# A change to a kernel

A Trainium2 kernel in raw Bass. Each change is traced through the code before it is run; then its result is given, and at the end why.

## The inputs

From the reference program:

~~~python
D_MODEL = 1024
BATCH = 1
SEQ = 512
DEPTH = 1
W_A = 512
A_GROUPS = 8
A_CONV = 3
W_B = 1024
LRU_HEADS = 8
LRU_HEAD_DIM = W_B // LRU_HEADS
B_CONV = 4
LRU_C = 8.0
W_C = 512
POOL_WINDOWS = (2, 4, 8, 16)
POOL_GROUPS = len(POOL_WINDOWS)
POOL_GROUP_DIM = W_C // POOL_GROUPS
N_BRANCH = 3
SPLITS = [W_A, 2 * W_A, 3 * W_A, 3 * W_A + W_B, 3 * W_A + 2 * W_B,
          3 * W_A + 2 * W_B + W_C, 3 * W_A + 2 * W_B + W_C + D_MODEL,
          3 * W_A + 2 * W_B + W_C + 2 * D_MODEL]
IN_COLS = 3 * W_A + 2 * W_B + W_C + N_BRANCH * D_MODEL
N_GROUPS = 4
EXPERTS_PER_GROUP = 4
N_EXPERTS = N_GROUPS * EXPERTS_PER_GROUP
TOP_K = 2
D_EXPERT = 512
EPS = 1e-6
kernel_name = "hybrid_conv_lru_pool_hmoe"
_drawn_inputs = setup_inputs
def setup_inputs(seed: int = 0) -> dict:
    key = jax.random.key(seed)
    ks = jax.random.split(key, 32)
    def nrm(k, shape, scale):
        return jax.random.normal(k, shape, jnp.float32) * scale
    L, D = DEPTH, D_MODEL
    u = jax.random.uniform(ks[12], (L, W_B), jnp.float32, minval=0.9, maxval=0.999)
    sig = u ** (1.0 / LRU_C)
    lam = jnp.log(sig) - jnp.log1p(-sig)
    return {
        "x": nrm(ks[0], (BATCH, SEQ, D), 1.0),
        "norm1_g": 1.0 + nrm(ks[1], (L, D), 0.02),
        "w_in": nrm(ks[2], (L, D, IN_COLS), D ** -0.5),
        "conv_a_w": nrm(ks[3], (L, A_CONV, W_A), A_CONV ** -0.5),
        "w_a_out": nrm(ks[4], (L, W_A, D), W_A ** -0.5),
        "conv_b_w": nrm(ks[5], (L, B_CONV, W_B), B_CONV ** -0.5),
        "conv_b_b": nrm(ks[6], (L, W_B), 0.01),
        "lru_wa": nrm(ks[7], (L, LRU_HEADS, LRU_HEAD_DIM, LRU_HEAD_DIM), LRU_HEAD_DIM ** -0.5),
        "lru_ba": nrm(ks[8], (L, LRU_HEADS, LRU_HEAD_DIM), 0.01),
        "lru_wx": nrm(ks[9], (L, LRU_HEADS, LRU_HEAD_DIM, LRU_HEAD_DIM), LRU_HEAD_DIM ** -0.5),
        "lru_bx": nrm(ks[10], (L, LRU_HEADS, LRU_HEAD_DIM), 0.01),
        "lru_lambda": lam,
        "w_b_out": nrm(ks[11], (L, W_B, D), W_B ** -0.5),
        "pool_w": nrm(ks[13], (L, POOL_GROUPS, POOL_GROUP_DIM, POOL_GROUP_DIM), POOL_GROUP_DIM ** -0.5),
        "pool_scale": 1.0 + nrm(ks[14], (L, W_C), 0.02),
        "w_c_out": nrm(ks[15], (L, W_C, D), W_C ** -0.5),
        "w_o": nrm(ks[16], (L, D, D), D ** -0.5),
        "norm2_g": 1.0 + nrm(ks[17], (L, D), 0.02),
        "router_grp_w": nrm(ks[18], (L, D, N_GROUPS), D ** -0.5),
        "router_grp_b": nrm(ks[19], (L, N_GROUPS), 0.01),
        "router_exp_w": nrm(ks[20], (L, D, N_EXPERTS), D ** -0.5),
        "router_exp_b": nrm(ks[21], (L, N_EXPERTS), 0.01),
        "moe_w1": nrm(ks[22], (L, N_EXPERTS, D, D_EXPERT), D ** -0.5),
        "moe_w3": nrm(ks[23], (L, N_EXPERTS, D, D_EXPERT), D ** -0.5),
        "moe_w2": nrm(ks[24], (L, N_EXPERTS, D_EXPERT, D), D_EXPERT ** -0.5),
        "final_g": 1.0 + nrm(ks[25], (D,), 0.02),
    }
def setup_inputs(seed=0):
    import zlib
    import numpy as np
    out = dict(_drawn_inputs(seed))
    spreads = {}
    factors = {'lru_ba': 64.0,
     'lru_bx': 64.0,
     'pool_scale': 10.815,
     'router_grp_b': 19.173,
     'router_exp_b': 35.441,
     'final_g': 7.87,
     'conv_b_b': 4.33,
     'norm2_g': 3.691}
    for name, (base, spread) in spreads.items():
        noise = np.random.default_rng([zlib.crc32(name.encode()), seed]).standard_normal(out[name].shape)
        drawn = base * np.exp(spread * noise) if base else spread * noise
        out[name] = __import__('jax').numpy.asarray(drawn.astype(out[name].dtype))
    for name, factor in factors.items():
        out[name] = (out[name] * factor).astype(out[name].dtype)
    return out
~~~

## The kernel

This version passes the check below. Parts that the changes do not touch are left out, as marked.

~~~python
from contextlib import ExitStack
import concourse.bass as bass
from concourse import mybir
P = 128
SEQ, D = 512, 1024
TT = SEQ // P
KD = D // P
NE, NG, EPG = 16, 4, 4
DE = 512
N = 512
RAW_SLOTS = 6
SUB_SLOTS = 4
EXTRAS = 7
SLOTS = (NE + EXTRAS) * P
WINDOWS = (2, 4, 8, 16)
BIG = 1.0e30
EPS = 1e-6
F32, F32R = mybir.dt.float32, mybir.dt.float32r
F16, I32, U32 = mybir.dt.float16, mybir.dt.int32, mybir.dt.uint32
ALU = mybir.AluOpType
ACT = mybir.ActivationFunctionType
AX_X = mybir.AxisListType.X
MUL, ADD, SUB = ALU.mult, ALU.add, ALU.subtract
JOBS = [
# ... lines 25 to 31 left out
NJ = len(JOBS)
TITLES = []
# ... lines 34 to 36 left out
JOB = {t: i for i, t in enumerate(TITLES)}
SUBS, CHUNK_OF_JOB = [], []
# ... lines 39 to 44 left out
MIX_CHUNKS, MIX_SUBS = _c, len(SUBS)
SUBS_BEFORE = [sum(1 for s in SUBS if s[0] < j) for j in range(NJ + 1)]
assert MIX_SUBS == SUBS_BEFORE[NJ]
ROWS = {}
# ... lines 49 to 53 left out
NROWS = _r
def trunk(nc, x, norm1_g, w_in, conv_a_w, w_a_out, conv_b_w, conv_b_b, lru_wa, lru_ba, lru_wx,
# ... lines 56 to 59 left out
    def chunks_of(w):
        return w.rearrange("(c k p) (m n) -> c m p k n", p=P, k=4, n=N)
# ... lines 62 to 65 left out
    y_dram = nc.dram_tensor("expert_rows", (SLOTS, D), F32, kind="Internal").ap()
    y_blocks = y_dram.rearrange("(b p) d -> b p d", p=P)
    with ExitStack() as ctx:
        def sb(name, shape, dt=F32):
            return ctx.enter_context(nc.sbuf_tensor(name, shape, dt))
        def sem(name):
            return ctx.enter_context(nc.semaphore(name))
        ps = ctx.enter_context(nc.psum_tensor("ps", [P, 8, N], F32))
# ... lines 74 to 118 left out
        y_out = flat["tc"][:, 0:D]
        y_last = flat["td"][:, 0:D]
# ... lines 121 to 125 left out
        hid_t_hi, hid_t_lo = h_hi[:, 0:4, 2 * P:3 * P], h_lo[:, 0:4, 2 * P:3 * P]
# ... lines 127 to 133 left out
        def s(name):
            if name not in named:
                named[name] = sem(name)
            return named[name]
# ... lines 138 to 141 left out
        def act_reads(j):
            return sum(reader[k] in ("act", "both") for k, _, _ in JOBS[:j + 1])
        def dve_reads(j):
            return sum(reader[k] in ("dve", "both") for k, _, _ in JOBS[:j + 1])
        def wait_job(engine, j):
            kind, arg, _ = JOBS[j]
            if kind[:5] == "lru_r":
                engine.wait_ge(s("lru_r_done"), arg + 1)
            else:
                engine.wait_ge(sub_used, SUBS_BEFORE[j + 1])
        def half_bank(h):
            return ps[:, 4 + 2 * h:6 + 2 * h, :].rearrange("p a (k s) -> p (a k) s", s=2 * P)
        def half_of(tokens, h):
            return tokens[:, 4 * h:4 * h + 4, 0:2 * P]
        def gate_of(g):
            return tb if g == 5 else sg
        def bank(j, q):
            return 4 * (j % 2) + q
        def col(name, i):
            r = ROWS[name] + i
            return cols[:, r:r + 1]
        def mix_sub(i):
            j, c, half, _ = SUBS[i]
            t = raw[:, c % RAW_SLOTS, 2 * half:2 * half + 2, :]
            if JOBS[j][0] == "pool":
                return raw[:, c % RAW_SLOTS, 0:1, :], 1
            return t, 2
        ROW_PARAMS = (("conv_b_w", conv_b_w, 32), ("norm1_g", norm1_g, 8), ("conv_a_w", conv_a_w, 12),
                      ("pool_scale", pool_scale, 4), ("conv_b_b", conv_b_b, 8), ("lru_ba", lru_ba, 8),
                      ("lru_bx", lru_bx, 8), ("lru_lambda", lru_lambda, 8))
        def load_rows(engine, params, arrived):
            for name, w, k in params:
                src = w if len(w.shape) == 2 else w.rearrange("l a c -> l (a c)")
                engine.dma_start(rows[ROWS[name]:ROWS[name] + k, :],
                                 src.rearrange("l (r c) -> (l r) c", c=P)).then_inc(s(arrived), 16)
        block = ctx.enter_context(nc.Block())
        def body_base(e):
            return (MIX_CHUNKS, MIX_SUBS, 0) if isinstance(e, int) and e == 0 else (MIX_CHUNKS + 4, MIX_SUBS + 8, e - 1)
        XTRA_BASE = (MIX_CHUNKS + 6 * NE, MIX_SUBS + 12 * NE)
        @block.sync
        def _(sp):
            def load(c0, turn, dst, src, subs_before):
                slot = c0 % RAW_SLOTS
                if subs_before is not None:
                    sp.wait_ge(lo_made, subs_before)
                sp.dma_start(dst, src).then_inc(raw_in[slot], 16)
            def chunk_end(c):
                if c < MIX_CHUNKS:
                    return sum(1 for q in SUBS if q[1] <= c)
                return MIX_SUBS + 2 * (c - MIX_CHUNKS + 1)
            for t in range(TT):
                sp.dma_start(m_rows[:, t, :], x_rows[t]).then_inc(s(f"x_in{t}"), 16)
            for j, (kind, arg, n) in enumerate(JOBS):
                for i in range((n + 1) // 2):
                    c = CHUNK_OF_JOB[j] + i
                    slot = c % RAW_SLOTS
                    free = chunk_end(c - RAW_SLOTS) if c >= RAW_SLOTS else None
                    if c == 1:
                        sp.wait_ge(s("rows_in"), 4 * 16)
                        sp.wait_ge(s("more_rows_in"), 4 * 16)
                    dst = raw[:, slot, :, :]
                    if kind in ("lru_r0", "lru_r1"):
                        h = slice(4 * arg, 4 * arg + 4)
                        if free is not None:
                            sp.wait_ge(lo_made, free)
                        for a, w in enumerate((lru_wa, lru_wx)):
                            sp.dma_start(raw[:, slot, a, :].rearrange("p (h j) -> p h j", j=P),
                                         w[0, h].rearrange("h i j -> i h j")).then_inc(s(f"lru_in{arg}"), 16)
                        sp.sem_inc(raw_in[slot], 16)
                        continue
                    if kind == "pool":
                        if free is not None:
                            sp.wait_ge(lo_made, free)
                        sp.dma_start(raw[:, slot, 0, :].rearrange("p (h j) -> p h j", j=P),
                                     pool_w[0].rearrange("h i j -> i h j")).then_inc(raw_in[slot], 16)
                        continue
                    if kind in ("a_out", "b_out", "c_out"):
                        src = {"a_out": w_a_c, "b_out": w_b_c, "c_out": w_c_c}[kind][i, arg]
                    elif kind == "w_o":
                        src = w_o_c[i, arg]
                    else:
                        src = w_in_c[i, arg // N]
                    load(c, 0, dst, src, free)
            def expert_chunk(c0, turn, src):
                load(c0, turn, raw[:, c0 % RAW_SLOTS, :, :], src,
                     12 * turn + chunk_end(c0 - RAW_SLOTS))
            for i, w in enumerate((w1_c, w1_c, w3_c, w3_c)):
                expert_chunk(MIX_CHUNKS + i, 0, w[0, i % 2])
            def body(e, last=False):
                c0 = MIX_CHUNKS + 4
                turn = e - 1
                if not last:
                    for i, w in enumerate((w1_c, w1_c, w3_c, w3_c)):
                        expert_chunk(c0 + i, turn, w[e, i % 2])
                for i in range(2):
                    expert_chunk(c0 + (i if last else 4 + i), turn, w2_c[e - 1, i])
            with sp.Fori(1, NE) as e:
                body(e)
            body(NE, last=True)
            sp.wait_ge(s("extras_known"), 1)
            n_extra = sp.value_load(xtra_i[0:1, 8:9], min_val=0, max_val=EXTRAS)
            with sp.If(n_extra > 0):
                with sp.Fori(0, EXTRAS) as j:
                    with sp.If(n_extra > j):
                        e = sp.value_load(xtra_i[0:1, bass.ds(j, 1)], min_val=0, max_val=NE - 1)
                        c0 = XTRA_BASE[0]
                        for i, w in enumerate((w1_c, w1_c, w3_c, w3_c, w2_c, w2_c)):
                            expert_chunk(c0 + i, j, w[e, i % 2])
            for t in range(TT):
                sp.wait_ge(s("final_rows"), t + 1)
                sp.dma_start(out_rows[t], y_got[t][0]).then_inc(s(f"stored{t}"), 16)
            for t in range(TT):
                sp.wait_ge(s(f"stored{t}"), 16)
        @block.gpsimd
        def _(pool):
# ... lines 257 to 295 left out
            pool.wait_ge(s("gated"), 24)
            pool.dma_start(norm2_row, norm2_g.partition_broadcast(P)).then_inc(s("norm_rows"), 16)
            pool.dma_start(final_row, final_g.rearrange("(l d) -> l d", l=1).partition_broadcast(P)).then_inc(s("norm_rows"), 16)
            pool.wait_ge(s("m_split"), 2)
            pool.dma_start(m_rows, x_rows.rearrange("t p d -> p t d")).then_inc(s("x_again"), 16)
            def carry_waits(n):
                if not (isinstance(n, int) and n == 0):
                    pool.wait_ge(s("ticks"), n)
                nc.gpsimd.tensor_tensor(tick[:, :], ones16[:, 0:1], ones16[:, 0:1], MUL).then_inc(s("ticks"), 1)
            def store(b, tick_no, rows_of=None):
                pool.wait_ge(s("y_left"), b + 1)
                pool.wait_ge(s("y_right"), b + 1)
                carry_waits(tick_no)
                pool.dma_start(y_blocks[b], y_out if rows_of is None else rows_of).then_inc(s("y_stored"), 16)
            store(0, 0)
            with pool.Fori(1, NE - 1) as e:
                store(e, e)
            def fetch(k, source):
                for t in range(TT):
                    nc.gpsimd.indirect_dma_start(out=y_got[t][k], out_offset=None, in_=source,
                                                 in_offset=bass.IndirectOffsetOnAxis(ap=pos_i[:, k, t:t + 1], axis=0)
                                                 ).then_inc(s(f"y_got{t}{k}"), 16)
            pool.wait_ge(s("extras_known"), 1)
            n_extra = pool.value_load(xtra_i[0:1, 8:9], min_val=0, max_val=EXTRAS)
            with pool.If(n_extra < 1):
                pool.wait_ge(lo_made, MIX_SUBS + 12 * NE)
                pool.wait_ge(s("y_stored"), 16 * (NE - 1))
                fetch(0, y_dram[0:(NE - 1) * P, :])
            store(NE - 1, NE - 1, y_last)
            pool.wait_ge(s("y_stored"), 16 * NE)
            with pool.If(n_extra > 0):
                with pool.Fori(0, EXTRAS) as j:
                    with pool.If(n_extra > j):
                        store(NE + j, NE + j)
                        pool.wait_ge(s("y_stored"), 16 * (NE + 1 + j))
                fetch(0, y_dram[:, :])
            fetch(1, y_dram[:, :])
        @block.scalar
        def _(act):
            made = [0]
            def hi_sub(dst_slot, src, cols_n):
                nc.scalar.activation(w_hi[:, dst_slot, 0:cols_n, :], src, ACT.Copy).then_inc(hi_made, 1)
            def split_next():
                i = made[0]
                j, c, half, _ = SUBS[i]
                if JOBS[j][0].startswith("lru"):
                    act.wait_ge(s(f"lru_in{JOBS[j][1]}"), 32)
                act.wait_ge(raw_in[c % RAW_SLOTS], 16 * (c // RAW_SLOTS + 1))
                if i >= SUB_SLOTS:
                    act.wait_ge(sub_used, i - SUB_SLOTS + 1)
                t, n = mix_sub(i)
                hi_sub(i % SUB_SLOTS, t, n)
                made[0] += 1
            def split_to(j):
                while made[0] < SUBS_BEFORE[min(j + 1, NJ)]:
                    split_next()
            def more(j):
                if made[0] < SUBS_BEFORE[min(j + 3, NJ)]:
                    split_next()
            def moe_hi(i0, turn, c0, k):
                c = c0 + k // 2
                act.wait_ge(raw_in[c % RAW_SLOTS], 16 * (turn + c // RAW_SLOTS + 1))
                act.wait_ge(sub_used, 12 * turn + (i0 + k - SUB_SLOTS + 1))
                hi_sub((i0 + k) % SUB_SLOTS, raw[:, c % RAW_SLOTS, 2 * (k % 2):2 * (k % 2) + 2, :], 2)
            act.wait_ge(s("eps_made"), 1)
            nc.scalar.activation(stat[:, 5, 0:1], eps_col[:, :], ACT.Sqrt).then_inc(s("table_in"), 1)
# ... lines 362 to 382 left out
            def hi_of(src, name_in, name_out, y0, src_wait=None):
                for q in range(4):
                    act.wait_ge(s(name_in), q + 1)
                    nc.scalar.activation(y_hi[:, y0 + q, :], src[:, q, :], ACT.Copy).then_inc(s(name_out), 1)
            for j, (kind, arg, n) in enumerate(JOBS):
                title = TITLES[j]
                split_to(j + 1)
                if kind == "a_c":
                    wait_job(act, j)
                    for q in range(4):
                        ins = nc.scalar.activation(tb[:, q, :], ps[:, bank(j, q), :], ACT.Copy).then_inc(s("a_c"), 1)
                    act.wait_ge(s("a_c"), 4)
                    act.sem_inc(act_read, 1)
                elif kind == "a_b":
                    hi_of(ta, "y_a", "y_a_hi", 0)
                elif kind == "c_u":
                    wait_job(act, j)
                    act.wait_ge(s("a_u"), 4)
                    for q in range(4):
                        nc.scalar.activation(tb[:, q, :], ps[:, bank(j, q), :], ACT.Copy).then_inc(s("c_u"), 1)
                    act.wait_ge(s("c_u"), 4)
                    act.sem_inc(act_read, 1)
# ... lines 405 to 484 left out
                elif kind == "b_out":
                    wait_job(act, JOB["gate5"])
                    for q in range(4):
                        act.wait_ge(s("m_sum"), 4 * arg + q + 1)
                        nc.scalar.activation(h_hi[:, 4 * arg + q, :], mt[:, 4 * arg + q, :], ACT.Copy).then_inc(s("m_hi"), 1)
            def root_of(t):
                act.wait_ge(s("x_mid"), t + 1)
                if t:
                    act.wait_ge(s("sq2"), t)
                nc.scalar.activation(flat["ta"][:, 0:D], m_rows[:, t, :], ACT.Square,
                                     accum_out=stat[:, 0, t:t + 1]).then_inc(s("sq2"), 1)
                act.wait_ge(s("ms2"), t + 1)
                nc.scalar.activation(stat[:, 2, t:t + 1], stat[:, 1, t:t + 1], ACT.Sqrt).then_inc(s("root2"), 1)
            def copy_h2_t(t):
                act.wait_ge(s("h2_turned"), t + 1)
                if t >= 2:
                    act.wait_ge(s("logits"), t - 1)
                b0 = bank(JOB["w_o0"], 2 * (t % 2))
                nc.scalar.activation(h2_t[t % 2].rearrange("p k s -> p (k s)"),
                                     ps[:, b0:b0 + 2, :].rearrange("p a b -> p (a b)"), ACT.Copy).then_inc(s("h2_t"), 1)
            def h2_hi(t):
                act.wait_ge(s("h2"), t + 1)
                nc.scalar.activation(rows_hi[:, t, :], h2_nat[t % 2], ACT.Copy).then_inc(s("h2_hi"), 1)
            c0, i0 = MIX_CHUNKS, MIX_SUBS
            root_of(0)
            root_of(1)
# ... lines 511 to 520 left out
            for k in range(4):
                moe_hi(i0, 0, c0, k)
            act.wait_ge(s("soft_in"), 1)
            nc.scalar.activation(rt[:, 14, :, 0:NG], rt[:, 13, :, 0:NG], ACT.Exp).then_inc(s("soft_exp"), 1)
            nc.scalar.activation(r1[:, 6, :], r1[:, 5, :], ACT.Exp).then_inc(s("soft_exp"), 1)
            def sel_hi(n, h, used=None):
                act.wait_ge(s("sel_got"), n + 1)
                if used is not None:
                    act.wait_ge(sub_used, used)
                nc.scalar.activation(half_of(h_hi, h), half_bank(h), ACT.Copy).then_inc(s("sel_hi"), 1)
            def silu_of(b, i, turn, first=False):
                act.wait_ge(sub_used, 12 * turn + (i + 4))
                if not first:
                    act.wait_ge(s("hid"), b)
                nc.scalar.activation(silu, ps[:, 0, :], ACT.Silu).then_inc(s("silu"), 1)
            def hid_hi(b):
                act.wait_ge(s("hid_turned"), b + 1)
                nc.scalar.activation(hid_t_hi, ps[:, 1, :].rearrange("p (k s) -> p k s", s=P),
                                     ACT.Copy).then_inc(s("hid_hi"), 1)
            def y_half(b, subs, turn, first=False):
                act.wait_ge(sub_used, 12 * turn + subs)
                if not first:
                    act.wait_ge(s("y_stored"), 16 * b)
                nc.scalar.activation(y_out[:, 0:N], ps[:, 2, :], ACT.Copy).then_inc(s("y_left"), 1)
            sel_hi(0, 0)
            sel_hi(1, 1)
            for k in range(4, 8):
                moe_hi(i0, 0, c0, k)
            silu_of(0, i0, 0, first=True)
            c1, i1 = MIX_CHUNKS + 4, MIX_SUBS + 8
            for k in range(4):
                moe_hi(i1, 0, c1, k)
            def body(e, odd, more_to_come=True, first=False, last=False):
                turn = e - 1
                hid_hi(e - 1)
                for k in range(4, 8):
                    moe_hi(i1, turn, c1, k)
                silu_of(e, i1, turn)
                for k in range(8, 12):
                    moe_hi(i1, turn, c1, k)
                for k in range(4):
                    if more_to_come and odd and k == 0:
                        sel_hi(e + 1, 0, 12 * turn + (i1 + 8))
                    elif more_to_come and odd and k == 1:
                        sel_hi(e + 2, 1)
                    if last and k == 3:
                        hid_hi(e)
                    moe_hi(i1, e, c1, k)
                y_half(e - 1, i1 + 12, turn, first)
            body(1, True, first=True)
            with act.Fori(2, NE - 2, 2) as e:
                body(e, False)
                body(e + 1, True)
            body(NE - 2, False)
            body(NE - 1, True, more_to_come=False, last=True)
            act.wait_ge(sub_used, 12 * (NE - 1) + (i1 + 4))
            for half, name in enumerate(("y_left", "y_right")):
                nc.scalar.activation(y_last[:, half * N:(half + 1) * N], ps[:, 2 + half, :], ACT.Copy).then_inc(s(name), 1)
            act.wait_ge(s("extras_known"), 1)
            n_extra = act.value_load(xtra_i[0:1, 8:9], min_val=0, max_val=EXTRAS)
            with act.If(n_extra > 0):
                with act.Fori(0, EXTRAS) as j:
                    with act.If(n_extra > j):
                        b = NE + j
                        cx, ix = XTRA_BASE
                        sel_hi(NE + 2 * j, 0)
                        sel_hi(NE + 2 * j + 1, 1)
                        for k in range(8):
                            moe_hi(ix, j, cx, k)
                        silu_of(b, ix, j)
                        for k in range(8, 12):
                            moe_hi(ix, j, cx, k)
                        hid_hi(b)
                        y_half(b, ix + 12, j)
            act.wait_ge(s("table_in"), 1)
            nc.scalar.activation(stat[:, 5, 0:1], eps_col[:, :], ACT.Sqrt).then_inc(s("table_in"), 1)
            for t in range(TT):
                act.wait_ge(s("merged"), t + 1)
                if t:
                    act.wait_ge(s("sq3"), t)
                nc.scalar.activation(flat["tb"][:, 0:D], m_rows[:, t, :], ACT.Square,
                                     accum_out=stat[:, 4, t:t + 1]).then_inc(s("sq3"), 1)
                act.wait_ge(s("sq3"), t + 1)
# ... lines 604 to 606 left out
        def _(dve):
            made = [0]
            steps = [0]
            V = nc.vector
            def link(ins):
                steps[0] += 1
                ins.then_inc(s("dve_step"), 1)
                dve.wait_ge(s("dve_step"), steps[0])
            def lo_sub(slot, src, n):
                V.tensor_tensor(w_lo[:, slot, 0:n, :], src, w_hi[:, slot, 0:n, :], SUB).then_inc(lo_made, 1)
            def split_next():
                i = made[0]
                dve.wait_ge(hi_made, i + 1)
                t, n = mix_sub(i)
                lo_sub(i % SUB_SLOTS, t, n)
                made[0] += 1
            def split_to(j):
                while made[0] < SUBS_BEFORE[min(j + 1, NJ)]:
                    split_next()
            def more(j):
                if made[0] < SUBS_BEFORE[min(j + 3, NJ)]:
                    split_next()
            def moe_lo(i0, turn, c0, k):
                dve.wait_ge(hi_made, 12 * turn + (i0 + k + 1))
                c = c0 + k // 2
                lo_sub((i0 + k) % SUB_SLOTS, raw[:, c % RAW_SLOTS, 2 * (k % 2):2 * (k % 2) + 2, :], 2)
            def square(t):
                dve.wait_ge(s(f"x_in{t}"), 16)
                V.tensor_tensor_reduce(out=flat["tb"][:, t // 2 * D:(t // 2 + 1) * D], in0=m_rows[:, t, :], in1=m_rows[:, t, :],
                                       scale=1.0, scalar=0.0, op0=MUL, op1=ADD,
                                       accum_out=stat[:, 0, t:t + 1]).then_inc(s(f"sq1_{t}"), 1)
            def scale(t):
                dve.wait_ge(s("root1"), t + 1)
                link(V.reciprocal(stat[:, 3, t:t + 1], stat[:, 2, t:t + 1]))
                V.tensor_scalar(m_rows[:, t, :], m_rows[:, t, :], stat[:, 3, t:t + 1], None, MUL).then_inc(s("x_scaled"), 1)
# ... lines 642 to 657 left out
            dve.wait_ge(s("iotas"), 10)
            for g, w in enumerate(WINDOWS):
                link(V.tensor_scalar(inv_cnt[:, g, :], inv_cnt[:, g, :], float(w), None, ALU.min))
            link(V.reciprocal(inv_cnt[:, :, :], inv_cnt[:, :, :]))
# ... lines 662 to 676 left out
            def lo_of(src, name_hi, name_out, y0):
                for q in range(4):
                    dve.wait_ge(s(name_hi), q + 1)
                    V.tensor_tensor(y_lo[:, y0 + q, :], src[:, q, :], y_hi[:, y0 + q, :], SUB).then_inc(s(name_out), 1)
            for j, (kind, arg, n) in enumerate(JOBS):
# ... lines 682 to 761 left out
                elif kind in ("b_x0", "b_x1"):
                    g = arg // N - 3
                    wait_job(dve, j)
                    for tap in (1, 2, 3):
                        for q in range(4):
# ... lines 767 to 771 left out
                            ins = V.scalar_tensor_tensor(out=ta[:, q, tap:], in0=ps[:, bank(j, q), 0:SEQ - tap],
                                                         scalar=col("conv_b_w", (3 - tap) * KD + c), in1=ta[:, q, tap:],
                                                         op0=MUL, op1=ADD)
                            ins.then_inc(s(f"x_b{g}") if tap == 3 else s(f"x_b{g}_sum"), 1)
                    dve.wait_ge(s(f"x_b{g}"), 4)
                    dve.sem_inc(dve_read, 1)
                    lo_of(ta, f"x_b{g}_hi", f"x_b{g}_lo", 4 * g)
                elif kind in ("lru_i0", "lru_i1"):
                    g = arg
                    for q in range(4):
                        dve.wait_ge(s(f"i{g}"), q + 1)
                        V.tensor_tensor(tc[:, q, :], tc[:, q, :], ta[:, q, :], MUL).then_inc(s(f"ix{g}"), 1)
                    more(j)
                    for q in range(4):
                        dve.wait_ge(s(f"t{g}"), q + 1)
                        dve.wait_ge(s(f"ix{g}"), q + 1)
                        link(V.tensor_scalar(ta[:, q, :], td[:, q, :], 1.0, None, ADD))
                        link(V.reciprocal(ta[:, q, :], ta[:, q, :]))
# ... lines 790 to 812 left out
            def h2_lo(t):
                dve.wait_ge(s("h2_hi"), t + 1)
                V.tensor_tensor(rows_lo[:, t, :], h2_nat[t % 2], rows_hi[:, t, :], SUB).then_inc(s("h2_lo"), 1)
# ... lines 816 to 846 left out
            def wide(v, n):
                return v.unsqueeze(2).to_broadcast([P, TT, n])
# ... lines 849 to 873 left out
            def slots(b, halves):
                if halves is not None:
                    dve.wait_ge(s("sel_got"), halves)
                V.tensor_tensor(one_hot.rearrange("p t (c s) -> p t c s", s=P),
                                slot_iota[:, :].unsqueeze(1).unsqueeze(1).to_broadcast([P, TT, 2, P]),
                                slot_tab[:, bass.ds(b, 2), :].rearrange("p c t -> p t c").unsqueeze(3).to_broadcast([P, TT, 2, P]),
                                ALU.is_equal).then_inc(s("slots"), 1)
            slots(0, None)
            link(V.tensor_scalar(cnt[:, 1, :], count, float(P), None, ALU.is_gt))
            for k in range(2, 4):
                moe_lo(i0, 0, c0, k)
            for k in (2, 3):
                link(V.scalar_tensor_tensor(out=cnt[:, 1, :], in0=count, scalar=float(k * P), in1=cnt[:, 1, :],
# ... lines 887 to 899 left out
            def sel_lo(n, h):
                dve.wait_ge(s("sel_hi"), n + 1)
                V.tensor_tensor(half_of(h_lo, h), half_bank(h), half_of(h_hi, h), SUB).then_inc(s("sel_lo"), 1)
            def hid_of(b, i, turn, first=False):
                dve.wait_ge(sub_used, 12 * turn + (i + 8))
                dve.wait_ge(s("silu"), b + 1)
                if not first:
                    dve.wait_ge(s("hid_turned"), b)
                V.tensor_tensor(hid, ps[:, 1, :], silu, MUL).then_inc(s("hid"), 1)
            def hid_lo(b):
                dve.wait_ge(s("hid_hi"), b + 1)
                V.tensor_tensor(hid_t_lo, ps[:, 1, :].rearrange("p (k s) -> p k s", s=P), hid_t_hi, SUB).then_inc(s("hid_lo"), 1)
            def y_half(b, subs, turn, first=False):
                dve.wait_ge(sub_used, 12 * turn + subs)
                if not first:
                    dve.wait_ge(s("y_stored"), 16 * b)
                V.tensor_copy(y_out[:, N:D], ps[:, 3, :]).then_inc(s("y_right"), 1)
            link(V.tensor_tensor(pos_two[:, 0, :], pos_rel[:, 0, :], pos_rel[:, 1, :], ALU.min))
            link(V.tensor_tensor(pos_two[:, 1, :], pos_rel[:, 0, :], pos_rel[:, 1, :], ALU.max))
            link(V.tensor_copy(pos_i[:, :, :], pos_two[:, :, :]))
            sel_lo(0, 0)
            sel_lo(1, 1)
            slots(2, 2)
            for k in range(2):
                v, w = rt[:, k, :, 0:EXTRAS + 2].rearrange("p t j -> p j t"), rt[:, 2 + k, :, 0:EXTRAS + 2].rearrange("p t j -> p j t")
# ... lines 925 to 941 left out
            for row, a, b in ((2, 0, 1), (3, 1, 0)):
                link(V.tensor_tensor(r1[:, 4, :], r1[:, 9, :], r1[:, a, :], MUL))
                link(V.tensor_tensor(r1[:, 5, :], r1[:, 10, :], r1[:, b, :], MUL))
                link(V.tensor_tensor(r1[:, row, :], r1[:, 4, :], r1[:, 5, :], ADD))
            c1, i1 = MIX_CHUNKS + 4, MIX_SUBS + 8
            for k in range(4, 8):
                moe_lo(i0, 0, c0, k)
            hid_of(0, i0, 0, first=True)
            for k in range(4):
                moe_lo(i1, 0, c1, k)
            def body(e, odd, more_to_come=True, first=False, last=False):
                turn = e - 1
                hid_lo(e - 1)
                for k in range(4, 8):
                    moe_lo(i1, turn, c1, k)
                if more_to_come and odd:
                    slots(e + 3, e + 3)
                for k in range(8, 12):
                    moe_lo(i1, turn, c1, k)
                hid_of(e, i1, turn)
                for k in range(4):
                    if more_to_come and odd and k < 2:
                        sel_lo(e + 1 + k, k)
                    if last and k == 3:
                        hid_lo(e)
                    moe_lo(i1, e, c1, k)
                y_half(e - 1, i1 + 12, turn, first)
            body(1, True, first=True)
            with dve.Fori(2, NE - 2, 2) as e:
                body(e, False)
                body(e + 1, True)
            body(NE - 2, False)
            body(NE - 1, True, more_to_come=False, last=True)
            def merge_first():
                for t in range(TT):
                    o = m_rows[:, t, :]
                    dve.wait_ge(s(f"y_got{t}0"), 16)
                    V.scalar_tensor_tensor(out=o, in0=y_got[t][0], scalar=r1[:, 2, t:t + 1], in1=o,
                                           op0=MUL, op1=ADD).then_inc(s("merged_first"), 1)
# ... lines 981 to 984 left out
            with dve.If(n_extra > 0):
                with dve.Fori(0, EXTRAS) as j:
                    with dve.If(n_extra > j):
                        b = NE + j
                        cx, ix = XTRA_BASE
                        sel_lo(NE + 2 * j, 0)
                        sel_lo(NE + 2 * j + 1, 1)
                        slots(b + 1, NE + 2 * j + 2)
                        for k in range(8):
                            moe_lo(ix, j, cx, k)
                        hid_of(b, ix, j)
                        for k in range(8, 12):
                            moe_lo(ix, j, cx, k)
                        hid_lo(b)
                        y_half(b, ix + 12, j)
            with dve.If(n_extra > 0):
                merge_first()
            def merge(t):
                o = m_rows[:, t, :]
                dve.wait_ge(s("merged_first"), t + 1)
                dve.wait_ge(s(f"y_got{t}1"), 16)
                V.scalar_tensor_tensor(out=o, in0=y_got[t][1], scalar=r1[:, 3, t:t + 1], in1=o,
                                       op0=MUL, op1=ADD).then_inc(s("merged"), 1)
            def final_of(t):
                dve.wait_ge(s("root3"), t + 1)
                link(V.reciprocal(stat[:, 7, t:t + 1], stat[:, 6, t:t + 1]))
                V.scalar_tensor_tensor(out=y_got[t][0], in0=m_rows[:, t, :], scalar=stat[:, 7, t:t + 1], in1=final_row,
                                       op0=MUL, op1=MUL).then_inc(s("final_rows"), 1)
# ... lines 1013 to 1018 left out
        def _(pe):
            T = nc.tensor
            def three(o, a_hi, a_lo, b_hi, b_lo, start, stop):
                T.matmul(o, a_hi, b_hi, start=start, stop=False)
                T.matmul(o, a_hi, b_lo, start=False, stop=False)
                return T.matmul(o, a_lo, b_hi, start=False, stop=stop)
            def turn_x(t, k):
                return T.transpose(ps[:, k, t * P:(t + 1) * P], m_rows[:, t, k * P:(k + 1) * P], ident[:, :])
# ... lines 1027 to 1041 left out
            def sub_ready(i):
                pe.wait_ge(lo_made, i + 1)
            def turn_h2(t):
                pe.wait_ge(s("h2"), t + 1)
                if t == 0:
                    pe.wait_ge(dve_read, dve_reads(JOB["w_o0"]))
                if t >= 2:
                    pe.wait_ge(s("h2_t"), t - 1)
                for k in range(KD):
                    ins = T.transpose(ps[:, bank(JOB["w_o0"], 2 * (t % 2) + k // 4), (k % 4) * P:(k % 4 + 1) * P],
                                      h2_nat[t % 2][:, k * P:(k + 1) * P], ident[:, :])
                ins.then_inc(s("h2_turned"), 1)
            def route(t):
                if t == 0:
                    pe.wait_ge(s("router_in"), 64)
                pe.wait_ge(s("h2_t"), t + 1)
                pe.wait_ge(s("x_mid"), t + 1)
                for k in range(KD):
                    ins = T.matmul(ps[:, bank(JOB["w_o1"], t), 0:20], h2_t[t % 2][:, k, :], w_r[:, k, :],
                                   start=(k == 0), stop=(k == KD - 1))
                ins.then_inc(s("logits"), 1)
            sub = [0]
            for j, (kind, arg, n) in enumerate(JOBS):
# ... lines 1065 to 1071 left out
                if kind in ("lru_r0", "lru_i0", "lru_r1", "lru_i1", "pool"):
# ... lines 1073 to 1083 left out
                    for q in range(4):
                        c = slice(q * P, (q + 1) * P)
                        ins = three(ps[:, bank(j, q), :], w_hi[:, slot, a, c], w_lo[:, slot, a, c],
                                    y_hi[:, y0 + q, :], y_lo[:, y0 + q, :], True, True)
                    ins.then_inc(s("lru_r_done") if kind[:5] == "lru_r" else sub_used, 1)
                    continue
                if kind == "w_o" and arg == 1:
# ... lines 1091 to 1120 left out
                elif kind == "b_out":
                    pe.wait_ge(s("y_b0_lo"), 4)
                rhs_hi, rhs_lo, y0 = (y_hi, y_lo, 4 if kind == "c_out" else 0) if "_out" in kind else (h_hi, h_lo, 0)
                for i in range(n):
                    sub_ready(sub[0])
                    if j == 0 and i > 1:
                        pe.wait_ge(s("h_lo"), 2 * i + 2)
                    if kind == "b_out" and i == 2:
                        pe.wait_ge(s("y_b1_lo"), 4)
                    if kind == "w_o":
                        pe.wait_ge(s("m_lo"), 2 * i + 2)
                    slot = sub[0] % SUB_SLOTS
                    for k in range(2):
                        kk = 2 * i + k
                        first, last = kk == 0, kk == 2 * n - 1
                        for q in range(4):
                            c = slice(q * P, (q + 1) * P)
                            if kind == "w_o":
                                ins = three(ps[:, bank(j, q), :], h_hi[:, kk, c], h_lo[:, kk, c],
                                            w_hi[:, slot, k, :], w_lo[:, slot, k, :], first, last)
                            else:
                                ins = three(ps[:, bank(j, q), :], w_hi[:, slot, k, c], w_lo[:, slot, k, c],
                                            rhs_hi[:, y0 + kk, :], rhs_lo[:, y0 + kk, :], first, last)
                    ins.then_inc(sub_used, 1)
                    sub[0] += 1
            pe.wait_ge(s("routed"), 1)
            rb = bank(JOB["w_o0"], 3)
            for t in range(TT + 1):
                o = ps[:, rb, t * NE:(t + 1) * NE]
                for u in range(min(t + 1, TT)):
                    ins = T.matmul(o, ltri[:, :] if u == t else ones16[:, :], routed16[:, u, :],
                                   start=(u == 0), stop=(u == min(t, TT - 1)))
            ins.then_inc(s("ranked"), 1)
            def gather(n, h, pairs=None, first=False):
                if pairs is not None:
                    pe.wait_ge(s("slots"), pairs)
                if isinstance(n, int) and n == 0:
                    pe.wait_ge(s("h2_lo"), TT)
                if not first:
                    pe.wait_ge(s("sel_lo"), n - 1)
                for k in range(4):
                    o = half_bank(h)[:, k, :]
                    c = slice((4 * h + k) * P, (4 * h + k + 1) * P)
                    for t in range(TT):
                        T.matmul(o, rows_hi[:, t, c], one_hot[:, t, :], start=(t == 0), stop=False)
                        ins = T.matmul(o, rows_lo[:, t, c], one_hot[:, t, :], start=False, stop=(t == TT - 1))
                ins.then_inc(s("sel_got"), 1)
            def turn_hid(b, first=False):
                pe.wait_ge(s("hid"), b + 1)
                if not first:
                    pe.wait_ge(s("hid_lo"), b)
                for k in range(4):
                    ins = T.transpose(ps[:, 1, k * P:(k + 1) * P], hid[:, k * P:(k + 1) * P], ident[:, :])
                ins.then_inc(s("hid_turned"), 1)
            def up(i0, turn, k0, o, odd, halves=None):
                at = slice(odd * P, odd * P + P)
                for i in range(4):
                    if halves is not None and i % 2 == 0:
                        pe.wait_ge(s("sel_lo"), halves - 1 + i // 2)
                    pe.wait_ge(lo_made, 12 * turn + (i0 + k0 + i + 1))
                    slot = (i0 + k0 + i) % SUB_SLOTS
                    for k in range(2):
                        kk = 2 * i + k
                        ins = three(o, h_hi[:, kk, at], h_lo[:, kk, at], w_hi[:, slot, k, :], w_lo[:, slot, k, :],
                                    kk == 0, kk == KD - 1)
                    ins.then_inc(sub_used, 1)
            def down(i0, turn, k0):
                for i in range(4):
                    pe.wait_ge(lo_made, 12 * turn + (i0 + k0 + i + 1))
                    slot = (i0 + k0 + i) % SUB_SLOTS
                    for k in range(2):
                        kk = 2 * (i % 2) + k
                        ins = three(ps[:, 2 + i // 2, :], hid_t_hi[:, kk, :], hid_t_lo[:, kk, :],
                                    w_hi[:, slot, k, :], w_lo[:, slot, k, :], kk == 0, kk == 3)
                    ins.then_inc(sub_used, 1)
            def w1_of(b, odd, halves, i0, turn, first=False):
                if not first:
                    pe.wait_ge(s("silu"), b)
                up(i0, turn, 0, ps[:, 0, :], odd, halves)
            def w3_of(b, odd, i0, turn, first=False):
                if not first:
                    pe.wait_ge(s("hid_lo"), b)
                up(i0, turn, 4, ps[:, 1, :], odd)
            def w2_of(b, i0, turn, k0, first=False):
                pe.wait_ge(s("hid_lo"), b + 1)
                if not first:
                    pe.wait_ge(s("y_left"), b)
                    pe.wait_ge(s("y_right"), b)
                down(i0, turn, k0)
            i0, i1 = MIX_SUBS, MIX_SUBS + 8
            gather(0, 0, 1, first=True)
            gather(1, 1, first=True)
            w1_of(0, False, 2, i0, 0, first=True)
            gather(2, 0, 2)
            w3_of(0, False, i0, 0, first=True)
            def body(e, odd, pair, first=False, more_to_come=True):
                turn_hid(e - 1, first)
                w1_of(e, odd, 2 * pair + 2, i1, e - 1)
                if more_to_come:
                    gather(e + 2, int(odd), None if odd else pair + 2)
                w3_of(e, odd, i1, e - 1)
                w2_of(e - 1, i1, e - 1, 8, first)
            body(1, True, 0, first=True)
            with pe.Fori(1, NE // 2 - 1) as pair:
                body(2 * pair, False, pair)
                body(2 * pair + 1, True, pair)
            body(NE - 2, False, NE // 2 - 1, more_to_come=False)
            body(NE - 1, True, NE // 2 - 1, more_to_come=False)
            turn_hid(NE - 1)
            w2_of(NE - 1, i1, NE - 1, 0)
            pe.wait_ge(s("extras_known"), 1)
            n_extra = pe.value_load(xtra_i[0:1, 8:9], min_val=0, max_val=EXTRAS)
            with pe.If(n_extra > 0):
                with pe.Fori(0, EXTRAS) as j:
                    with pe.If(n_extra > j):
                        b = NE + j
                        ix = XTRA_BASE[1]
                        gather(NE + 2 * j, 0, NE // 2 + 1 + j)
                        gather(NE + 2 * j + 1, 1)
                        w1_of(b, False, NE + 2 * j + 2, ix, j)
                        w3_of(b, False, ix, j)
                        turn_hid(b)
                        w2_of(b, ix, j, 8)
_INS = ["x", "norm1_g", "w_in", "conv_a_w", "w_a_out", "conv_b_w", "conv_b_b", "lru_wa", "lru_ba", "lru_wx",
        "lru_bx", "lru_lambda", "w_b_out", "pool_w", "pool_scale", "w_c_out", "w_o", "norm2_g", "router_grp_w",
        "router_grp_b", "router_exp_w", "router_exp_b", "moe_w1", "moe_w3", "moe_w2", "final_g"]
def kernel(**inputs):
    import numpy as _np
    import concourse.bacc as _bacc
    from concourse import mybir as _mybir
    from concourse.bass_utils import run_bass_kernel_spmd as _run
    nc = _bacc.Bacc("TRN2", target_bir_lowering=False, num_devices=1)
    arrays, args = {}, []
    for name in _INS:
        a = _np.ascontiguousarray(inputs[name])
        arrays[f"in_{name}_dram"] = a
        args.append(nc.dram_tensor(f"in_{name}_dram", a.shape, _mybir.dt.from_np(a.dtype), kind="ExternalInput").ap())
    args.append(nc.dram_tensor("out_0_dram", (1, SEQ, D), F32, kind="ExternalOutput").ap())
# ... lines 1259 to 1262 left out
~~~

## The check

Each version is built for the chip and then run in the instruction-level simulator with its race detector on. The run must end, and the outputs must be finite and agree with the reference within bounds. A version can fail by a data race, a semaphore race, a deadlock, NaN or inf, wrong values, a read of memory that it has not written, or a refusal by the build. The simulator fills memory that was never written with NaN and refuses most reads of bytes that still belong to an earlier tile.

## Change 1, to the kernel above

~~~diff
--- before.py
+++ after.py
@@ -238,6 +238,8 @@
             with sp.Fori(1, NE) as e:
                 body(e)
             body(NE, last=True)
+            sp.wait_ge(s("y_last"), 2)
+            sp.dma_start(y_blocks[NE - 1], y_last).then_inc(s("y_last_stored"), 16)
             sp.wait_ge(s("extras_known"), 1)
             n_extra = sp.value_load(xtra_i[0:1, 8:9], min_val=0, max_val=EXTRAS)
             with sp.If(n_extra > 0):
@@ -302,11 +304,11 @@
                 if not (isinstance(n, int) and n == 0):
                     pool.wait_ge(s("ticks"), n)
                 nc.gpsimd.tensor_tensor(tick[:, :], ones16[:, 0:1], ones16[:, 0:1], MUL).then_inc(s("ticks"), 1)
-            def store(b, tick_no, rows_of=None):
-                pool.wait_ge(s("y_left"), b + 1)
-                pool.wait_ge(s("y_right"), b + 1)
-                carry_waits(tick_no)
-                pool.dma_start(y_blocks[b], y_out if rows_of is None else rows_of).then_inc(s("y_stored"), 16)
+            def store(b, n):
+                pool.wait_ge(s("y_left"), n + 1)
+                pool.wait_ge(s("y_right"), n + 1)
+                carry_waits(n)
+                pool.dma_start(y_blocks[b], y_out).then_inc(s("y_stored"), 16)
             store(0, 0)
             with pool.Fori(1, NE - 1) as e:
                 store(e, e)
@@ -321,13 +323,12 @@
                 pool.wait_ge(lo_made, MIX_SUBS + 12 * NE)
                 pool.wait_ge(s("y_stored"), 16 * (NE - 1))
                 fetch(0, y_dram[0:(NE - 1) * P, :])
-            store(NE - 1, NE - 1, y_last)
-            pool.wait_ge(s("y_stored"), 16 * NE)
+            pool.wait_ge(s("y_last_stored"), 16)
             with pool.If(n_extra > 0):
                 with pool.Fori(0, EXTRAS) as j:
                     with pool.If(n_extra > j):
-                        store(NE + j, NE + j)
-                        pool.wait_ge(s("y_stored"), 16 * (NE + 1 + j))
+                        store(NE + j, NE - 1 + j)
+                        pool.wait_ge(s("y_stored"), 16 * (NE + j))
                 fetch(0, y_dram[:, :])
             fetch(1, y_dram[:, :])
         @block.scalar
@@ -537,10 +538,10 @@
                 act.wait_ge(s("hid_turned"), b + 1)
                 nc.scalar.activation(hid_t_hi, ps[:, 1, :].rearrange("p (k s) -> p k s", s=P),
                                      ACT.Copy).then_inc(s("hid_hi"), 1)
-            def y_half(b, subs, turn, first=False):
+            def y_half(n, subs, turn, first=False):
                 act.wait_ge(sub_used, 12 * turn + subs)
                 if not first:
-                    act.wait_ge(s("y_stored"), 16 * b)
+                    act.wait_ge(s("y_stored"), 16 * n)
                 nc.scalar.activation(y_out[:, 0:N], ps[:, 2, :], ACT.Copy).then_inc(s("y_left"), 1)
             sel_hi(0, 0)
             sel_hi(1, 1)
@@ -565,8 +566,10 @@
                         sel_hi(e + 2, 1)
                     if last and k == 3:
                         hid_hi(e)
+                        y_half(e - 1, i1 + 12, turn)
                     moe_hi(i1, e, c1, k)
-                y_half(e - 1, i1 + 12, turn, first)
+                if not last:
+                    y_half(e - 1, i1 + 12, turn, first)
             body(1, True, first=True)
             with act.Fori(2, NE - 2, 2) as e:
                 body(e, False)
@@ -574,8 +577,8 @@
             body(NE - 2, False)
             body(NE - 1, True, more_to_come=False, last=True)
             act.wait_ge(sub_used, 12 * (NE - 1) + (i1 + 4))
-            for half, name in enumerate(("y_left", "y_right")):
-                nc.scalar.activation(y_last[:, half * N:(half + 1) * N], ps[:, 2 + half, :], ACT.Copy).then_inc(s(name), 1)
+            for half in range(2):
+                nc.scalar.activation(y_last[:, half * N:(half + 1) * N], ps[:, 4 + half, :], ACT.Copy).then_inc(s("y_last"), 1)
             act.wait_ge(s("extras_known"), 1)
             n_extra = act.value_load(xtra_i[0:1, 8:9], min_val=0, max_val=EXTRAS)
             with act.If(n_extra > 0):
@@ -591,7 +594,7 @@
                         for k in range(8, 12):
                             moe_hi(ix, j, cx, k)
                         hid_hi(b)
-                        y_half(b, ix + 12, j)
+                        y_half(NE - 1 + j, ix + 12, j)
             act.wait_ge(s("table_in"), 1)
             nc.scalar.activation(stat[:, 5, 0:1], eps_col[:, :], ACT.Sqrt).then_inc(s("table_in"), 1)
             for t in range(TT):
@@ -909,10 +912,10 @@
             def hid_lo(b):
                 dve.wait_ge(s("hid_hi"), b + 1)
                 V.tensor_tensor(hid_t_lo, ps[:, 1, :].rearrange("p (k s) -> p k s", s=P), hid_t_hi, SUB).then_inc(s("hid_lo"), 1)
-            def y_half(b, subs, turn, first=False):
+            def y_half(n, subs, turn, first=False):
                 dve.wait_ge(sub_used, 12 * turn + subs)
                 if not first:
-                    dve.wait_ge(s("y_stored"), 16 * b)
+                    dve.wait_ge(s("y_stored"), 16 * n)
                 V.tensor_copy(y_out[:, N:D], ps[:, 3, :]).then_inc(s("y_right"), 1)
             link(V.tensor_tensor(pos_two[:, 0, :], pos_rel[:, 0, :], pos_rel[:, 1, :], ALU.min))
             link(V.tensor_tensor(pos_two[:, 1, :], pos_rel[:, 0, :], pos_rel[:, 1, :], ALU.max))
@@ -962,10 +965,12 @@
                 for k in range(4):
                     if more_to_come and odd and k < 2:
                         sel_lo(e + 1 + k, k)
-                    if last and k == 3:
+                    if last and k == 2:
                         hid_lo(e)
+                        y_half(e - 1, i1 + 12, turn)
                     moe_lo(i1, e, c1, k)
-                y_half(e - 1, i1 + 12, turn, first)
+                if not last:
+                    y_half(e - 1, i1 + 12, turn, first)
             body(1, True, first=True)
             with dve.Fori(2, NE - 2, 2) as e:
                 body(e, False)
@@ -996,7 +1001,7 @@
                         for k in range(8, 12):
                             moe_lo(ix, j, cx, k)
                         hid_lo(b)
-                        y_half(b, ix + 12, j)
+                        y_half(NE - 1 + j, ix + 12, j)
             with dve.If(n_extra > 0):
                 merge_first()
             def merge(t):
@@ -1184,13 +1189,13 @@
                         ins = three(o, h_hi[:, kk, at], h_lo[:, kk, at], w_hi[:, slot, k, :], w_lo[:, slot, k, :],
                                     kk == 0, kk == KD - 1)
                     ins.then_inc(sub_used, 1)
-            def down(i0, turn, k0):
+            def down(i0, turn, k0, banks=2):
                 for i in range(4):
                     pe.wait_ge(lo_made, 12 * turn + (i0 + k0 + i + 1))
                     slot = (i0 + k0 + i) % SUB_SLOTS
                     for k in range(2):
                         kk = 2 * (i % 2) + k
-                        ins = three(ps[:, 2 + i // 2, :], hid_t_hi[:, kk, :], hid_t_lo[:, kk, :],
+                        ins = three(ps[:, banks + i // 2, :], hid_t_hi[:, kk, :], hid_t_lo[:, kk, :],
                                     w_hi[:, slot, k, :], w_lo[:, slot, k, :], kk == 0, kk == 3)
                     ins.then_inc(sub_used, 1)
             def w1_of(b, odd, halves, i0, turn, first=False):
@@ -1201,11 +1206,11 @@
                 if not first:
                     pe.wait_ge(s("hid_lo"), b)
                 up(i0, turn, 4, ps[:, 1, :], odd)
-            def w2_of(b, i0, turn, k0, first=False):
+            def w2_of(b, n, i0, turn, k0, first=False):
                 pe.wait_ge(s("hid_lo"), b + 1)
                 if not first:
-                    pe.wait_ge(s("y_left"), b)
-                    pe.wait_ge(s("y_right"), b)
+                    pe.wait_ge(s("y_left"), n)
+                    pe.wait_ge(s("y_right"), n)
                 down(i0, turn, k0)
             i0, i1 = MIX_SUBS, MIX_SUBS + 8
             gather(0, 0, 1, first=True)
@@ -1219,7 +1224,7 @@
                 if more_to_come:
                     gather(e + 2, int(odd), None if odd else pair + 2)
                 w3_of(e, odd, i1, e - 1)
-                w2_of(e - 1, i1, e - 1, 8, first)
+                w2_of(e - 1, e - 1, i1, e - 1, 8, first)
             body(1, True, 0, first=True)
             with pe.Fori(1, NE // 2 - 1) as pair:
                 body(2 * pair, False, pair)
@@ -1227,8 +1232,10 @@
             body(NE - 2, False, NE // 2 - 1, more_to_come=False)
             body(NE - 1, True, NE // 2 - 1, more_to_come=False)
             turn_hid(NE - 1)
-            w2_of(NE - 1, i1, NE - 1, 0)
+            pe.wait_ge(s("hid_lo"), NE)
+            down(i1, NE - 1, 0, banks=4)
             pe.wait_ge(s("extras_known"), 1)
+            pe.wait_ge(s("y_last"), 2)
             n_extra = pe.value_load(xtra_i[0:1, 8:9], min_val=0, max_val=EXTRAS)
             with pe.If(n_extra > 0):
                 with pe.Fori(0, EXTRAS) as j:
@@ -1240,7 +1247,7 @@
                         w1_of(b, False, NE + 2 * j + 2, ix, j)
                         w3_of(b, False, ix, j)
                         turn_hid(b)
-                        w2_of(b, ix, j, 8)
+                        w2_of(b, NE - 1 + j, ix, j, 8)
 _INS = ["x", "norm1_g", "w_in", "conv_a_w", "w_a_out", "conv_b_w", "conv_b_b", "lru_wa", "lru_ba", "lru_wx",
         "lru_bx", "lru_lambda", "w_b_out", "pool_w", "pool_scale", "w_c_out", "w_o", "norm2_g", "router_grp_w",
         "router_grp_b", "router_exp_w", "router_exp_b", "moe_w1", "moe_w3", "moe_w2", "final_g"]
~~~

### Trace

1. The hunks in order.
 - SP: after `body(NE, last=True)`, waits `y_last` ≥ 2, stores td's `y_last` into `y_blocks[15]`, increments `y_last_stored`.
 - Pool: `store(b, n)` counts by n; block 15's store is gone; fetches follow a `y_last_stored` wait; extras use n = 15+j and `y_stored` ≥ 16*(16+j).
 - ACT: `y_half` takes n. In the last body, `y_half(14)` moves before `moe_hi` k=3. The final evacuation reads banks 4 and 5 and increments `y_last` twice.
 - DVE: in the last body, `hid_lo(15)` and `y_half(14)` move before `moe_lo` k=2. Extras use n = 15+j.
 - PE: `down` gains `banks`, with 4 for block 15. `w2_of` takes n. `y_last` ≥ 2 is waited before extras.

2. Sub counts. With i1 = MIX_SUBS+8, call B = i1+180 the `sub_used` count after `w2_of(14)`. Subs total 8 + 12*15 + 4 = 192 past MIX_SUBS, which is B+4. This agrees with Pool's `MIX_SUBS + 12 * NE`.

3. Can the moved DVE work deadlock? DVE in body 15 runs `hid_lo(14)`, lo 4 to 11 (`lo_made` = B), `hid_of(15)`, then lo 0 and 1 of turn 15 (B+2). It then waits `hid_hi` ≥ 16. ACT reaches `hid_hi(15)` at k == 3, after `moe_hi` k=2.
 That `moe_hi` needs `sub_used` ≥ 180+i1+2-3 = B-1. PE's last sub of `w2_of(14)` needs only `lo_made` ≥ B. `hid_hi(15)` needs `hid_turned` ≥ 16, so PE must issue `turn_hid(15)`, which needs `hid` ≥ 16 and `hid_lo` ≥ 15. Both are earlier on DVE. Nothing in this chain needs lo 2 or lo 3 of turn 15.

4. Is the raw chunk for `moe_hi` k=2 available? SP's last body loads c0+1 at turn 15 after `lo_made` ≥ 12*15 + MIX_SUBS + 2*(1-1) = B-8. That is already reached, and SP's new wait comes after both loads. No cycle.

5. `y_half(14)` on ACT waits `sub_used` ≥ 12*14+i1+12 = B and `y_stored` ≥ 16*14. Stores 0 to 13 need `y_left` and `y_right` up to 14, which body 14 supplies. DVE's copy waits the same values. `moe_hi` k=3 then needs `sub_used` ≥ B, already met. DVE's lo 2 needs `hi_made` ≥ B+3, which ACT made before `hid_hi(15)`; lo 3 needs B+4, which follows ACT's `y_half`. ACT waits nothing from DVE there.

6. Is hid_t overwritten while PE still reads it? `hid_hi(15)` waits for the transposes, which PE issues after the matmuls of `w2_of(14)`; the Trainium skill states in "TensorE: Matmul & The Clock Gate" that matmuls complete in program order. `hid_lo(15)` follows `hid_hi`, and PE's `down` waits `s("hid_lo"), NE` = 16. The removed `y_left`/`y_right` waits protected banks 2 and 3, which this `down` no longer writes.

7. Are banks 4 and 5 free? They are `half_bank(0)`. The last main gathers are `gather(14, 0)` in body 12 and `gather(15, 1)` in body 13. Body 14 has pair 7, halves 16, and `up` waits `sel_lo` ≥ 15 and then 16. `sel_lo(14)` read banks 4 and 5 after `sel_hi(14)`, so both readers are finished. Rank and logits readers lie before the gathers; their code is partly left out, but bank 4/5 users of that stage had to end before `gather(0, 0)` too.

8. Collisions near the end: ACT reads bank 2, DVE bank 3, PE writes bank 1 by transposes and then 4 and 5. The bank 1 readers are `hid_hi(15)` then `hid_lo(15)`, chained. Final ACT reads of 4 and 5 wait `sub_used` ≥ 12*15+i1+4 = B+4, after every matmul. `down` writes bank 4 for i=0,1 and bank 5 for i=2,3, with start at kk == 0 in each and stop at kk == 3. Values land in the halves ACT copies.

9. With extras, `gather(16, 0)` rewrites banks 4 and 5. PE's `pe.wait_ge(s("y_last"), 2)` stands ahead of it, and both increments are ACT's evacuations. `w2_of(16, 15, ...)` waits `y_left` and `y_right` ≥ 15, meaning `y_half` 0 to 14 have read banks 2 and 3. For j=3, it waits 18: fifteen main plus three extra copies. Right.

10. Pool counts. Main stores are n=0 to 14, ticks 15, `y_stored` 240. Extra j=0: `y_left` ≥ 16, ticks ≥ 15, then `y_stored` ≥ 256, the sixteenth store on this semaphore. ACT and DVE `y_half(15)` wait 240, so y_out is free. j=6: y_half waits 16*21 = 336 (15+6 stores) and Pool waits 352. Only one store is in flight at a time, since each copy waits the preceding store's full count, so partial DMA increments cannot satisfy an earlier threshold.

11. What did the removed `y_stored` ≥ 256 wait cover? `fetch(1)` reads all blocks. With no extras, Pool waited 240 within its `If`; with extras, it waited at least 256 in the loop. Block 15 is covered by `pool.wait_ge(s("y_last_stored"), 16)` on both paths. The early `fetch(0)` reads only `(NE - 1) * P` rows, disjoint from SP's write.

12. Could `y_got` buffers alias td or something PE still reads? Their definition is left out. The early fetch keeps the `lo_made` and 240 waits. `lo_made` at its total also follows both earlier reads of raw. `fetch(1)` formerly waited for ACT's evacuation and the td store; `y_last_stored` implies both, through SP's `y_last` ≥ 2.

13. Is y_last's memory intact while SP reads? ACT writes td only after B+4, as formerly. No printed later writer uses td; the extras path's `y_half` writes tc. SP's DMA from SBUF to DRAM is a plain same-dtype copy, legal on that queue. The full count of 16 means it landed, per "DMA: Bandwidth & Descriptors".

14. Do semaphores suffice? Two names are added. The total cannot be formed with lines left out; two more names are a small risk. Each of `y_last`, `y_last_stored`, `y_left` and `y_right` has one incrementing engine or DMA; `y_right` loses its former second one.

15. Weighing: no cycle, uncovered reader or miscounted threshold was found on either extras path. The riskiest access is PE's write of block 15 into banks 4 and 5, closed by `pe.wait_ge(s("sel_lo"), halves - 1 + i // 2)` before it and by `pe.wait_ge(s("y_last"), 2)` after it. The forecast is a pass, with residual risk in the hidden aliases and the semaphore total.

Verdict before the run: it passes the check (chance of passing: 87 in 100).

### Result

The version passed the check.

## Why change 1 passed

A near version failed with a semaphore race:

~~~text
SemaphoreRace: Activation (I-1375) increments semaphore 138:y_right from 15 to 16 and is not ordered after Pool (I-344)'s wait for it >= 15, which can be met by DVE (I-2696) (incremented it to 15) and also by this update: on hardware the wait may pass after either.
~~~

From that version to this one (the hunks that bear on the fault; 9 others are left out):

~~~diff
--- before.py
+++ after.py
@@ -239,4 +239,6 @@
                 body(e)
             body(NE, last=True)
+            sp.wait_ge(s("y_last"), 2)
+            sp.dma_start(y_blocks[NE - 1], y_last).then_inc(s("y_last_stored"), 16)
             sp.wait_ge(s("extras_known"), 1)
             n_extra = sp.value_load(xtra_i[0:1, 8:9], min_val=0, max_val=EXTRAS)
@@ -303,9 +305,9 @@
                     pool.wait_ge(s("ticks"), n)
                 nc.gpsimd.tensor_tensor(tick[:, :], ones16[:, 0:1], ones16[:, 0:1], MUL).then_inc(s("ticks"), 1)
-            def store(b, tick_no, rows_of=None):
-                pool.wait_ge(s("y_left"), b + 1)
-                pool.wait_ge(s("y_right"), b + 1)
-                carry_waits(tick_no)
-                pool.dma_start(y_blocks[b], y_out if rows_of is None else rows_of).then_inc(s("y_stored"), 16)
+            def store(b, n):
+                pool.wait_ge(s("y_left"), n + 1)
+                pool.wait_ge(s("y_right"), n + 1)
+                carry_waits(n)
+                pool.dma_start(y_blocks[b], y_out).then_inc(s("y_stored"), 16)
             store(0, 0)
             with pool.Fori(1, NE - 1) as e:
@@ -322,11 +324,10 @@
                 pool.wait_ge(s("y_stored"), 16 * (NE - 1))
                 fetch(0, y_dram[0:(NE - 1) * P, :])
-            store(NE - 1, NE - 1, y_last)
-            pool.wait_ge(s("y_stored"), 16 * NE)
+            pool.wait_ge(s("y_last_stored"), 16)
             with pool.If(n_extra > 0):
                 with pool.Fori(0, EXTRAS) as j:
                     with pool.If(n_extra > j):
-                        store(NE + j, NE + j)
-                        pool.wait_ge(s("y_stored"), 16 * (NE + 1 + j))
+                        store(NE + j, NE - 1 + j)
+                        pool.wait_ge(s("y_stored"), 16 * (NE + j))
                 fetch(0, y_dram[:, :])
             fetch(1, y_dram[:, :])
@@ -575,6 +578,6 @@
             body(NE - 1, True, more_to_come=False, last=True)
             act.wait_ge(sub_used, 12 * (NE - 1) + (i1 + 4))
-            for half, name in enumerate(("y_left", "y_right")):
-                nc.scalar.activation(y_last[:, half * N:(half + 1) * N], ps[:, 4 + half, :], ACT.Copy).then_inc(s(name), 1)
+            for half in range(2):
+                nc.scalar.activation(y_last[:, half * N:(half + 1) * N], ps[:, 4 + half, :], ACT.Copy).then_inc(s("y_last"), 1)
             act.wait_ge(s("extras_known"), 1)
             n_extra = act.value_load(xtra_i[0:1, 8:9], min_val=0, max_val=EXTRAS)
@@ -965,6 +968,8 @@
                     if last and k == 2:
                         hid_lo(e)
+                        y_half(e - 1, i1 + 12, turn)
                     moe_lo(i1, e, c1, k)
-                y_half(e - 1, i1 + 12, turn, first)
+                if not last:
+                    y_half(e - 1, i1 + 12, turn, first)
             body(1, True, first=True)
             with dve.Fori(2, NE - 2, 2) as e:
~~~

The easiest break is the count on `y_right`. In the starting kernel ACT's last evacuation raised `y_right` to 16, a semaphore DVE otherwise raises. That was ordered: `w2_of(NE - 1, ...)` made PE wait `y_left` and `y_right` ≥ 15 before `down`, and ACT waited for that `down` through `sub_used`.

With banks 4 and 5, `down(i1, NE - 1, 0, banks=4)` waits only for `hid_lo` and `lo_made`. In the near version ACT still raised `y_right` there, while DVE's `y_half` for block 14 came after its last `moe_lo`. Nothing placed DVE's increment to 15 before ACT's. The message says so: Pool's wait ≥ 15 can be met by DVE's update or by ACT's. Pool could then store block 14's `y_out` before DVE wrote its right half (likely harm, not run).

Here ACT's evacuation ends in `.then_inc(s("y_last"), 1)`, and SP stores the block after `sp.wait_ge(s("y_last"), 2)`. `y_right` is left to DVE, so Pool's threshold n + 1 means DVE's copy n. The extras are renumbered to n = 15 + j, so no count is missing. The rule, that a wait must not be open to either of two unordered increments meeting it without the other, comes from the message.

DVE's `y_half` now also precedes `moe_lo` k = 2, which `down` needs; that is a second ordering.

On a chip. No chip run of this version is shown, and a pass in the simulator leaves that open.

The trace in hindsight. The forecast was right. Step 14 holds the deciding fact, that `y_right` loses its second incrementing engine, but it gives the fact in passing and traces no race.

Step 1 is false in "fetches follow a `y_last_stored` wait": the early `fetch(0)` under `n_extra < 1` comes before it, as step 11 in effect allows. Step 6 says the removed waits "protected banks 2 and 3"; they also ordered ACT's `y_right` increment after DVE's, which the trace missed. Step 15 accordingly ranks the banks as riskiest. The counts in steps 2, 5, 9 and 10 recount correctly.

Steps 7, 12 and 14 lean on left-out lines: earlier users of banks 4 and 5, `y_got`, and the semaphore total. The result settles the build and the executed path in the simulator; which extras path ran is not printed.

To carry over. When a change removes a wait because its buffer moved, check whether that wait also ordered two engines' increments of one semaphore that a third engine waits on.
